# A change to a kernel

A Trainium2 kernel in Tile. Each change is traced through the code before it is run; then its result is given, and at the end why.

## The inputs

From the reference program:

~~~python
D_MODEL = 1024
BATCH = 1
SEQ = 512
DEPTH = 2
CHUNK = 64
N_MIXERS = 2
N_CONV_LAYERS = (DEPTH + 1) // 2
N_SSD_LAYERS = DEPTH // 2
N_MOD = 6
EPS = 1e-6
SC_WIDTH = 3
M_EXPAND = 2
M_D_INNER = M_EXPAND * D_MODEL
M_HEAD_DIM = 64
M_N_HEADS = M_D_INNER // M_HEAD_DIM
M_N_GROUPS = 8
M_HEADS_PER_GROUP = M_N_HEADS // M_N_GROUPS
M_D_STATE = 128
M_CONV_WIDTH = 4
M_CONV_DIM = M_D_INNER + 2 * M_N_GROUPS * M_D_STATE
M_IN_DIM = M_D_INNER + M_CONV_DIM + M_N_HEADS
SSD_CHUNK = CHUNK
D_FF = -(-8 * D_MODEL // (3 * 256)) * 256
kernel_name = "hybrid_shortconv_ssd_streaming_trunk"
_drawn_inputs = setup_inputs
def setup_inputs(seed: int = 0) -> dict:
    key = jax.random.key(seed)
    ks = jax.random.split(key, 20)
    f32 = jnp.float32
    nrm = lambda k, shape, scale: jax.random.normal(k, shape, f32) * scale
    dt_init = jnp.exp(jax.random.uniform(ks[11], (N_SSD_LAYERS, M_N_HEADS), f32,
                                         np.log(1e-3), np.log(1e-1)))
    return {
        "x": nrm(ks[0], (BATCH, SEQ, D_MODEL), 1.0),
        "c": nrm(ks[1], (BATCH, D_MODEL), 1.0),
        "ada_w": nrm(ks[2], (D_MODEL, DEPTH * N_MOD * D_MODEL), 0.5 * D_MODEL ** -0.5),
        "ada_b": nrm(ks[3], (DEPTH * N_MOD * D_MODEL,), 0.02),
        "norm_g": 1.0 + nrm(ks[4], (DEPTH, 4, D_MODEL), 0.02),
        "a_w_in": nrm(ks[5], (N_CONV_LAYERS, D_MODEL, 3 * D_MODEL), D_MODEL ** -0.5),
        "a_conv_w": nrm(ks[6], (N_CONV_LAYERS, SC_WIDTH, D_MODEL), SC_WIDTH ** -0.5),
        "a_w_out": nrm(ks[7], (N_CONV_LAYERS, D_MODEL, D_MODEL), D_MODEL ** -0.5),
        "m_w_in": nrm(ks[8], (N_SSD_LAYERS, D_MODEL, M_IN_DIM), D_MODEL ** -0.5),
        "m_conv_w": nrm(ks[9], (N_SSD_LAYERS, M_CONV_WIDTH, M_CONV_DIM), M_CONV_WIDTH ** -0.5),
        "m_conv_b": nrm(ks[10], (N_SSD_LAYERS, M_CONV_DIM), 0.02),
        "m_dt_bias": dt_init + jnp.log(-jnp.expm1(-dt_init)),
        "m_a_log": jnp.log(jax.random.uniform(ks[12], (N_SSD_LAYERS, M_N_HEADS), f32, 1.0, 16.0)),
        "m_d": 1.0 + nrm(ks[13], (N_SSD_LAYERS, M_N_HEADS), 0.1),
        "m_norm_g": 1.0 + nrm(ks[14], (N_SSD_LAYERS, M_D_INNER), 0.02),
        "m_w_out": nrm(ks[15], (N_SSD_LAYERS, M_D_INNER, D_MODEL), M_D_INNER ** -0.5),
        "f_w_in": nrm(ks[16], (DEPTH, D_MODEL, 2 * D_FF), D_MODEL ** -0.5),
        "f_w_out": nrm(ks[17], (DEPTH, D_FF, D_MODEL), D_FF ** -0.5),
    }
def setup_inputs(seed=0):
    import zlib
    import numpy as np
    out = dict(_drawn_inputs(seed))
    spreads = {}
    factors = {'norm_g': 2.715, 'm_conv_b': 8.0, 'm_d': 28.264, 'm_norm_g': 42.831}
    for name, (base, spread) in spreads.items():
        noise = np.random.default_rng([zlib.crc32(name.encode()), seed]).standard_normal(out[name].shape)
        drawn = base * np.exp(spread * noise) if base else spread * noise
        out[name] = __import__('jax').numpy.asarray(drawn.astype(out[name].dtype))
    for name, factor in factors.items():
        out[name] = (out[name] * factor).astype(out[name].dtype)
    return out
~~~

## The kernel

This version passes the check below. Parts that the changes do not touch are left out, as marked.

~~~python
from contextlib import ExitStack
import concourse.bass as bass
import concourse.tile as tile
from concourse import mybir
from concourse.masks import make_identity, make_upper_triangular
from concourse._compat import with_exitstack
F32 = mybir.dt.float32
F32R = mybir.dt.float32r
AF = mybir.ActivationFunctionType
ALU = mybir.AluOpType
AX = mybir.AxisListType
PSUM = bass.MemoryType.PSUM
DRAM = bass.MemoryType.DRAM
P = 128
T = 512
D = 1024
KD = D // P
DFF = 2816
NF = DFF // P
# ... lines 20 to 30 left out
PRODUCTS = (("A", "b11", "a11"), ("B", "b21", "a12"), ("C", "b22", "a12"), ("D", "b12", "s1"),
            ("A", "b22", "a11"), ("A", "b11", "a21"), ("A", "b21", "a22"))
@with_exitstack
def trunk_kernel(
# ... lines 35 to 37 left out
    m_conv_b, m_dt_bias, m_a_log, m_d, m_norm_g, m_w_out, f_w_in, f_w_out,
    out,
):
# ... lines 41 to 148 left out
    def ada_first(j, i, staged, cpad):
# ... lines 150 to 168 left out
        sums = small(2)
        dve.tensor_reduce(sums, pa[:, 256:512].rearrange("p (b g r) -> p b g r", b=2, r=32)[:, :, :, 0],
                          axis=AX.X, op=ADD)
        dve.tensor_add(m2, sums, b2)
# ... lines 173 to 177 left out
    def load_w(srcs, nk=KD, k0=0, later=None):
        st = wst_p.tile([P, 8, 256], F32, tag="wst", name="wst")
        o = 0
        for m, c0, n in srcs:
            dma(st[:, :nk, o:o + n], m[k0 * P:(k0 + nk) * P, c0:c0 + n].rearrange("(k p) f -> p k f", p=P))
            o += n
        res = []
        for b in range(o // P):
            w = whl_p.tile([P, 2, 8, P], F32R, tag="whl", name="whl")
            sw = st[:, :nk, b * P:(b + 1) * P]
            if later is None:
                split_w(sw, w, nk)
            else:
                later.append((lambda sw=sw, w=w: act.copy(w[:, 0, :nk, :], sw),
                              lambda sw=sw, w=w: dve.tensor_tensor(w[:, 1, :nk, :], sw,
                                                                   w[:, 0, :nk, :].bitcast(F32), SUB)))
            res.append(w)
        return res
    def load_wo(m, hf, k0, nk, later=None, stage=None):
        src = m[k0 * P:(k0 + nk) * P, hf * T:(hf + 1) * T].rearrange("(k p) f -> p k f", p=P)
# ... lines 198 to 201 left out
        for k in range(0, nk, 2):
# ... lines 203 to 208 left out
            if later is None:
                split_w(sk, w, 2)
            else:
                later.append(lambda sk=sk, w=w: split_w(sk, w, 2))
            res += [(k0 + k, w, 0), (k0 + k + 1, w, 1)]
        return res
    def load_rows(m, hf, k0, nk, stage=None):
        src = m[k0 * P:(k0 + nk) * P, hf * T:(hf + 1) * T].rearrange("(k p) f -> p k f", p=P)
# ... lines 217 to 220 left out
        else:
            raws = [stage() for _ in range(0, nk, 2)]
            for k, raw in enumerate(raws):
                dma(raw, src[:, 2 * k:2 * k + 2, :])
        def split(k, raw):
            w = whl_p.tile([P, 2, 2, T], F32R, tag="whl", name="whlo")
            split_w(raw, w, 2)
            return [(k0 + k, w, 0), (k0 + k + 1, w, 1)]
        return [lambda k=k, raw=raw: split(2 * k, raw) for k, raw in enumerate(raws)]
    def load_lead(srcs, tile4, later=None):
# ... lines 231 to 239 left out
        for b in range(o // P):
            parts = [tile4([P, 2, 4, P], F32R, "whl4") for _ in range(2)]
            for i, w in enumerate(parts):
                def op(w=w, src=st[:, 4 * i:4 * i + 4, b * P:(b + 1) * P]):
                    split_w(src, w, 4)
                if later is None:
                    op()
                else:
                    later.append(op)
# ... lines 249 to 263 left out
    def in_chunk(w, h):
        pst = mm_ps("ip")
        mm_chunk(pst, w, h)
        return pst
# ... lines 268 to 315 left out
""".split()
    LATE = 3
    def out_begin(s, w, get_act, K, gg, xn_tile, first, lead, after, stage=None, ys=None, held=None, values=(),
# ... lines 319 to 322 left out
        def mm_tiles(hf, ks, tiles, get=get_act):
            for k, wt, kk in ks:
                a = get(k)
                for t in tiles:
                    tk = slice(t * P, (t + 1) * P)
                    pst = ys[hf][t]
                    for i, (al, wl) in enumerate(((0, 0), (0, 1), (1, 0))):
# ... lines 330 to 350 left out
        class Boundary:
            def __init__(self, tail):
                self.tail = tail
# ... lines 354 to 361 left out
            def m0(self, _, t):
                mm_tiles(0, self.tail[0], [t])
            def m1a(self, _, t):
                mm_tiles(1, self.tail[1][:2], [t])
            def m1b(self, _, t):
                mm_tiles(1, self.tail[1][2:], [t])
# ... lines 368 to 468 left out
        def finish(tail=None, ws=None, hooks=()):
            if tail == ():
                return mm_tiles
            bd = Boundary(tail or [load_wo(w, 0, K - 2, 2), load_wo(w, 1, K - 4, 4)])
# ... lines 473 to 497 left out
    class Units:
        FACTORS = {"P1": ("X", 0, "A"), "P2": ("X", 4, "B"), "P3": ("S", 0, "C"), "P4": ("Z", 4, "A"),
                   "P5": ("Y", 0, "C"), "P6": ("Y", 4, "A"), "P7": ("Z", 0, "A")}
        FIRST = ("P1", "P5", "P2")
        def __init__(self, w1, h, tq, sums_w, s_tile, raw_at, gates, raw_done, count):
            self.w1, self.h, self.tq, self.sums_w = w1, h, tq, sums_w
            self.s_tile, self.raw_at, self.gates, self.raw_done, self.count = s_tile, raw_at, gates, raw_done, count
            self.staged, self.wts, self.banks, self.outs = {}, {}, {}, {}
        def cols(self, u, f, kh=None):
            c0 = u % 2 * DFF + (4 + u // 2 * 2 + f) * P
            rows = slice(0, D) if kh is None else slice(kh * T, (kh + 1) * T)
            return self.w1[rows, c0:c0 + P].rearrange("(k p) f -> p k f", p=P)
# ... lines 510 to 549 left out
        def moving(self, q, k, hl):
# ... lines 551 to 554 left out
            i = ("P5", "P6", "P7", "P4").index(q)
            return self.tq[i // 2][:, i % 2, hl, k, :]
        def product(self, u, q):
            kind, k0, r = self.FACTORS[q]
            if q in self.FIRST:
                self.banks[r, u] = (aux_ps if r == "B" else mm_ps)(f"s{r}")
            dst, w = self.banks[r, u][:, HALVES[0]], self.wts[kind, u]
            for k in range(4):
                for i, (wl, al) in enumerate(((0, 0), (0, 1), (1, 0))):
                    pe.matmul(dst, w[:, wl, k0 + k, :], self.moving(q, k, al), skip_group_check=True,
                              start=q in self.FIRST and k == 0 and i == 0, stop=k == 3 and i == 2)
# ... lines 566 to 582 left out
        def c22(self, u):
            o, (lo, hi) = self.out_of(u, 1), HALVES
            dve.scalar_tensor_tensor(o[:, hi], self.banks["A", u][:, lo], -1.0, o[:, hi], MUL, SUB)
            if u % 2 == 0:
                act.activation(o[:, hi], o[:, hi], AF.Silu)
        def c21(self, u):
            o, f, lo = self.out_of(u, 1), 5 + u // 2 * 2, HALVES[0]
            act.activation(o[:, lo], self.banks["A", u][:, lo], AF.Copy if u % 2 else AF.Silu, scale=-1.0)
            if u % 2:
                dve.tensor_mul(o, o, self.gates[f])
                self.raw_done(f)
            else:
                self.gates[f] = o
    class Values:
# ... lines 597 to 615 left out
        def sums(self, b):
            va, vb, k, (lo, hi) = self.va, self.vb[b], self.half[b], HALVES
            dve.tensor_tensor(va[:, k, hi], vb[:, :, hi], va[:, k, hi], SUB)
            dve.tensor_add(vb[:, :, hi], vb[:, :, hi], va[:, k, lo])
# ... lines 620 to 638 left out
    with ExitStack() as ph:
        sums_p, first_p = ExitStack(), ExitStack()
        gx = ph.enter_context(tc.tile_pool(name="gx", bufs=1, side="right", reuse_waits="tile"))
        ada_p.append(sums_p.enter_context(tc.tile_pool(name="adap", bufs=3, side="right", reuse_waits="tile")))
# ... lines 643 to 664 left out
        def lead_load(kp, step=2):
            st = lead_src[kp] = wst_p.tile([P, 2, 768], F32, tag="wst", name="wst_l")
            for k in range(0, 2, step):
                yield
                for i, c0 in enumerate((D, 2 * D, 0)):
# ... lines 670 to 715 left out
        def ffn_lead(i, tile4):
            w1 = f_w_in[i]
            return [lambda later=None, c0=c0: load_lead([(w1, c0, 256)], tile4, later) for c0 in (0, DFF, 256)]
        def all_of(loads):
            return lambda: [w for load in loads for w in load()]
        def ffn_after(i):
            return lambda: load_w([(f_w_in[i], DFF + 256, 256)])
        with tc.manual_schedule(engines={PE_ENGINE, mybir.EngineType.SP, mybir.EngineType.Activation,
# ... lines 724 to 793 left out
            def step(name):
# ... lines 795 to 829 left out
                elif name[:2] == "k0" and name[2] in "abc":
# ... lines 831 to 865 left out
            splits, ws, acts, us, ggs = [], [], [], {}, []
            t0 = {}
            def load_pair(p):
                jp, kind = 2 + p // 3 * 2, (1, 2, 0)[p % 3]
                ws.extend(load_w([(w_in0, kind * D + jp * P, 256)], later=splits))
            def split(k):
                for op in splits[k]:
# ... lines 873 to 923 left out
            def w_prep(i):
                w = w_c[i] = whl_p.tile([P, 2, 2, T], F32R, tag="whl", name="whlo")
                for p in range(2):
                    src = b_(PRODUCTS[i][1], p)
                    act.copy(w[:, 0, p, :], src)
                    dve.tensor_tensor(w[:, 1, p, :], src, w[:, 0, p, :].bitcast(F32), SUB)
            def a_prep(i):
                a = a_c[i] = tile4([P, 2, 2, 256], F32R, "ao")
                for p in range(2):
                    src = a_(PRODUCTS[i][2], p)
                    act.copy(a[:, 0, p, :], src)
                    dve.tensor_tensor(a[:, 1, p, :], src, a[:, 0, p, :].bitcast(F32), SUB)
            def bank(r, t):
                return ys_c["ABCD".index(r) // 2][{"A": 2, "B": 0, "C": 0, "D": 2}[r] + t]
            def product(i):
                r = PRODUCTS[i][0]
                if bank(r, 0) is None:
                    hf, t = "ABCD".index(r) // 2, {"A": 2, "B": 0, "C": 0, "D": 2}[r]
                    ys_c[hf][t:t + 2] = [(aux_ps, mm_ps)[hf](f"y{hf}{t + q}") for q in range(2)]
                for sub in range(2):
                    tk = slice(sub * P, (sub + 1) * P)
                    for p in range(2):
                        for k, (al, wl) in enumerate(((0, 0), (0, 1), (1, 0))):
                            pe.matmul(bank(r, sub), a_c[i][:, al, p, tk], w_c[i][:, wl, p, :],
                                      start=i < 4 and p == 0 and k == 0, stop=False, skip_group_check=True)
# ... lines 949 to 958 left out
            def square_begin():
                w_prep(2)
# ... lines 961 to 963 left out
            early = {7: begin_sums, 8: lambda: row_sums("a21", "a11", "a21", SUB), 9: lambda: a_prep(1),
                     10: lambda: a_prep(3), 11: lambda: a_prep(0), 12: sums_end, 13: lambda: a_prep(2),
                     14: lambda: (a_prep(4), a_prep(5)), 15: lambda: (w_prep(1), a_prep(6)), 16: lambda: (square_begin(), row_split()), 17: lambda: w_prep(0)}
            for name in OPENING.split():
                step(name)
            for p in range(2):
                load_pair(p)
# ... lines 971 to 981 left out
            tiles = []
# ... lines 983 to 985 left out
            for k in range(18):
                i, jp = k % 6, 2 + k // 6 * 2
                if k % 2 == 0 and k < 14:
                    load_pair(k // 2 + 2)
# ... lines 990 to 994 left out
                elif k == 12:
                    for p in range(2):
                        add_(b_("b12", p), b_("b11", p))
                tiles.append(in_chunk(ws[k], h))
                if i == 0 and k:
                    lows.append(gate_b(jp - 1, tiles[k - 1]))
                elif i in (1, 2):
                    gate_c(jp + i - 1, tiles[k - 1])
                elif i in (3, 4):
                    gate_v(jp + i - 3, tiles[k - 1])
                    taps(jp + i - 3)
                elif i == 5:
                    lows.append(gate_b(jp, tiles[k - 1]))
# ... lines 1008 to 1030 left out
            product(1)
            w_prep(3)
            product(2)
# ... lines 1034 to 1038 left out
            lows.append(gate_b(KD - 1, tiles[17]))
# ... lines 1040 to 1042 left out
            for p in range(2):
                add_(b_("b21", p), b_("b22", p))
                pool.tensor_tensor(b_("b11", p), b_("b22", p), b_("b11", p), SUB)
            product(0)
# ... lines 1047 to 1050 left out
            product(3)
# ... lines 1052 to 1055 left out
            w_prep(5)
            ws0 = lead[0](todo[0])
            product(4)
            for t in range(2):
                dve.tensor_tensor(pd[:, t, :], pd[:, t, :], bank("A", t), SUB)
            plain(0, row45[:1], (0, 1))
            w_prep(6)
            product(5)
            tail = [load_wo(w_out0, 0, KD - 2, 2, todo[3], ada_tile)]
            ws0 += lead[1](todo[1])
            tail.append(load_wo(w_out0, 1, KD - 4, 4, todo[4], ada_tile))
            ws0 += lead[2](todo[2])
            for t in range(2):
                dve.tensor_add(bank("C", t), bank("C", t), pd[:, t, :])
            for t in range(2):
                act.activation(less[:, t, :], bank("A", t), AF.Copy, scale=-1.0)
            plain(0, row45[1:], (0, 1))
            for op in lows + todo[0]:
                op()
            product(6)
            for t in range(2):
                dve.tensor_add(bank("D", t), bank("D", t), less[:, t, :])
            plain(0, row45, (2, 3))
            for op in todo[3] + todo[4] + todo[1] + todo[2]:
                op()
            madds = ada_begin(3)
            put_off, quarters[:] = quarters[:], []
# ... lines 1083 to 1089 stand in the diff
        s_first = [ffp.tile([P, 2, 4, P], F32R, tag="ffx", name="wss")]
        tq = [ffp.tile([P, 2, 2, 4, 256], F32R, tag="ffa", name="tq0")]
        s_first.append(ffp.tile([P, 2, 4, P], F32R, tag="ffy", name="wss"))
        tq.insert(0, sa.tile([P, 2, 2, 4, 256], F32R, tag="wxa", name="tq1"))
        sums_w = sa.tile([P, 2, 2, 4, P], F32, tag="wxb", name="sg")
        raw1 = sa.tile([P, 4, T], F32, tag="raw1", name="raw1")
        raw3, raw2 = [sa.tile([P, 4, T], F32, tag=f"raw{q}", name=f"raw{q}") for q in (3, 2)]
        s1t = sa.tile([P, NS // 2, 256], F32, tag="s1t", name="s1t")
        raw = [sa.tile([P, 4, T], F32, tag="raw0", name="raw0"), raw1, raw2, raw3]
        wx, ff4 = [], []
        def s_tile(u):
            return s_first[u] if u < 2 else ffp.tile([P, 2, 4, P], F32R, tag="ff" + "xy"[u % 2], name="wss")
        def ff_tile(f):
            if f < NS + 4:
                if not ff4:
                    ff4.append(ffp.tile([P, 4, 2, T], F32R, tag="ffa", name="ff4"))
                return ff4[0][:, f - NS]
            return ffp.tile([P, 2, T], F32R, tag="ff" + "xy"[f % 2], name=f"ff{f}")
        lead_p = []
        def tile4l(shape, dtype, name):
            return lead_p[0].tile(shape, dtype, tag="b", name=name)
        xns = []
        def xn_lead():
            xn = xns.pop(0)
            return xn[:, 0, :], xn[:, 1, :]
        ssd_lead = [lambda later, srcs=srcs: load_lead([(wm_in, c0, n) for c0, n in srcs], tile4l, later)
                    for srcs in (((DIN, P), (DIN + P, P)), ((2 * DIN, P), (2 * DIN + D, P)), ((0, P), (P, P)))]
        h, lead_ps, rest, more = begun
        acts, ws, splits, gates, lows, todo, ggs = {}, list(more), [(), ()], {}, [], [], []
        w2 = f_w_out[0]
        ys, held, bank = [[None] * 4, [None] * 4], {}, {}
        def load_pair(p):
            ws.extend(load_w([(f_w_in[0], p % 2 * DFF + (4 + p // 2 * 2) * P, 256)], later=splits))
        def gate(f, pst):
            gates[f] = t2("g")
            act.activation(gates[f], pst, AF.Silu)
# ... lines 1126 to 1136 left out
        def up(f, pst):
            g = gates[f]
            if f < NS:
                dve.tensor_mul(raw[f // 4][:, f % 4, :], pst, g)
                raw_done(f)
                return
            a = acts[f] = ff_tile(f)
            dve.tensor_mul(g, pst, g)
            act.copy(a[:, 0, :], g)
            lows.append(lambda: dve.tensor_tensor(a[:, 1, :], g, a[:, 0, :].bitcast(F32), SUB))
        def low_parts(n=None):
            while lows and n != 0:
                lows.pop(0)()
                n = None if n is None else n - 1
# ... lines 1151 to 1156 left out
        def sums(n):
            for _ in range(n):
                have = len(fins)
                next(madds, None)
                if len(fins) > have:
                    todo.append(ada_end(have))
# ... lines 1163 to 1188 left out
        at = {item: q for q, item in enumerate(seq)}
# ... lines 1190 to 1193 left out
        def plain_load(hf, k0, src):
            dma(src, w2[k0 * P:(k0 + 2) * P, hf * T:(hf + 1) * T].rearrange("(k p) f -> p k f", p=P))
            return src
        def w_prep(item):
            w = w_of[item] = whl_p.tile([P, 2, 2, T], F32R, tag="whl", name="whlo")
            if item[0] == "p":
                split_w(plain[item[1:3]], w, 2)
                return
            (i, p), _ = tiles_s[item[1]]
            name = PRODUCTS[i][1]
            if p not in w4 and name[2] == "1":
                todo_w = [(slice(0, 2), wx[p // 2][:, :, int(name[1]) - 1, :])]
            else:
                todo_w = [(q, b_(name, p + q)) for q in range(2)]
            for sl, src in todo_w:
                act.copy(w[:, 0, sl, :], src)
                dve.tensor_tensor(w[:, 1, sl, :], src, w[:, 0, sl, :].bitcast(F32), SUB)
        def a_prep(item):
            if item[0] == "p":
                return
            a = a_of[item] = ao_p[0].tile([P, 2, 2, 256], F32R, tag="ao", name="ao")
            (i, p), _ = tiles_s[item[1]]
            src = a_(PRODUCTS[i][2], p, 2)
            act.copy(a[:, 0], src)
            dve.tensor_tensor(a[:, 1], src, a[:, 0].bitcast(F32), SUB)
            if i == 0:
                dve.tensor_tensor(a_("a11", p, 2), a_("s1", p, 2), a_("a11", p, 2), SUB)
            elif i == 1:
                dve.tensor_add(a_("a12", p, 2), a_("a12", p, 2), a_("a11", p, 2))
        def product(item):
            for sub in range(2):
                for q, (i, p) in enumerate(tiles_s[item[1]]):
                    r = PRODUCTS[i][0]
                    if (r, sub) not in bank:
                        bank[r, sub] = (aux_ps if r in "AB" else mm_ps)(f"c{r}")
                        hf, t = {"B": (0, 0), "A": (0, 2), "C": (1, 0), "D": (1, 2)}[r]
                        ys[hf][t + sub] = bank[r, sub]
                        first = True
                    else:
                        first = False
                    w, a, tk = w_of[item], a_of[item], slice(sub * P, (sub + 1) * P)
                    for k, (wl, al) in enumerate(((0, 0), (1, 0), (0, 1))):
                        pe.matmul(bank[r, sub], a[:, al, q, tk], w[:, wl, q, :], start=first and k == 0,
                                  stop=False, skip_group_check=True)
        def behind(q):
            for t in range(2):
# ... lines 1240 to 1247 left out
                elif q == at["s", 6 * per - 1]:
                    held[1, 2 + t] = c22[:, t, :]
                    act.activation(c22[:, t, :], bank["A", t], AF.Copy, scale=-1.0)
            for p in range(n_s):
# ... lines 1252 to 1255 left out
                if q == 9 + p:
                    dve.tensor_tensor(b_("b11", p), b_("b22", p), b_("b11", p), SUB)
        with tc.manual_schedule(engines={PE_ENGINE, mybir.EngineType.SP, mybir.EngineType.Activation,
                                         mybir.EngineType.DVE, mybir.EngineType.Pool}):
            part_of = Units(f_w_in[0], h, tq, sums_w, s_tile, lambda f: raw[f // 4][:, f % 4, :], gates,
                            raw_done, UN1)
# ... lines 1262 to 1266 left out
            part_of.fetch(0)
            rest(0)
            gate(0, lead_ps[0])
# ... lines 1270 to 1273 left out
            sums(2)
# ... lines 1275 to 1281 left out
            for b in range(2):
                vs.sums(b)
            gate(1, lead_ps[1])
            rest(3)
            for b, k in enumerate(vs.half):
                vs.hi(1, vs.vb[b][:, :, hi_], k, -1.0)
                vs.lo(1, vs.vb[b][:, :, hi_], k, -1.0)
            rest(4)
            gate(2, lead_ps[4])
            vs.hi(2, va[:, :, hi_])
            vs.lo(2, va[:, :, hi_])
            part_of.fetch(1)
            part_of.split_x(0)
            part_of.sum_y(0)
            rest(5)
            gate(3, lead_ps[5])
            acc = [in_chunk(more[0], h)]
            up(0, lead_ps[2])
            part_of.split_y(0)
            up(1, lead_ps[3])
            acc.append(in_chunk(more[1], h))
            part_of.sum_s(0)
            part_of.split_s(0)
            vs.fours()
            up(2, acc[0])
            values = []
# ... lines 1308 to 1321 stand in the diff
                    un.c12(v)
                else:
                    up(3, acc[1])
                un.low_x(u + 1)
                if u:
                    un.product(v, "P7")
                un.keep(u, "A", 0, lo_)
                un.product(u, "P5")
                if u:
                    un.c22(v)
                low_parts(1)
                un.product(u, "P2")
                un.keep(u, "C", 1, hi_)
                if u:
                    un.product(v, "P4")
# ... lines 1337 to 1343 stand in the diff
                    un.sum_y(u + 1)
                    un.sum_s(u + 1)
                un.product(u, "P6")
                if u:
                    un.c21(v)
# ... lines 1349 to 1355 stand in the diff
                un.keep(u, "A", 0, hi_)
                if not end:
# ... lines 1358 to 1397 stand in the diff
                if half == 0:
                    st = pair_st[k] = wst_p.tile([P, 8, 256], F32, tag="wst", name="wst")
                    for i in range(2):
                        w = ws[k + i] = whl_p.tile([P, 2, 8, P], F32R, tag="whl", name="whl")
                        src = st[:, :, i * P:(i + 1) * P]
                        splits[k + i] = (lambda w=w, src=src: act.copy(w[:, 0], src),
                                         lambda w=w, src=src: dve.tensor_tensor(w[:, 1], src,
                                                                                w[:, 0].bitcast(F32), SUB))
                c0 = (k - 2) // 2 % 2 * DFF + (4 + (k - 2) // 4 * 2) * P
                dma(pair_st[k][:, 4 * half:4 * half + 4, :],
                    f_w_in[0][half * T:(half + 1) * T, c0:c0 + 256].rearrange("(k p) f -> p k f", p=P))
            for k in range(k0, last + 1):
                if k - k % 2 + 4 <= last:
                    load_pair_at(k - k % 2 + 4, k % 2)
                if k < k0 + 6:
                    for i in (0, 2):
                        x_load((k - k0) % 3, i + (k - k0) // 3)
                if k in (last - 2, last - 1):
                    xy_load(n_s - 2 + k - last + 2)
                tiles[k] = in_chunk(ws[k], h)
                for step in todo:
                    next(step, None)
                q, j = divmod(k - 3, 4)
                if j < 2:
                    gate(4 + 2 * q + j, tiles[k - 1])
                else:
                    up(2 + 2 * q + j, tiles[k - 1])
                for op in splits.get(k + 2, ()):
                    op()
                low_parts()
                sums({last - 3: 2, last - 1: 2, last: 0}.get(k, 1))
                if k == 2 * NF - 12:
                    ggs.append(make_gg(1, gg_tile))
                if k == last - 1:
# ... lines 1432 to 1437 left out
                    gotp = ph.enter_context(tc.tile_pool(name="gotp", bufs=1, side="right", reuse_waits="tile"))
                    c22 = gotp.tile([P, 2, T], F32, tag="c22", name="c22")
                if k >= last - 1:
                    w_prep(seq[k - last + 1])
                    a_prep(seq[k - last + 1])
            w_prep(seq[2])
            a_prep(seq[2])
            up(NF - 1, tiles[last])
# ... lines 1446 to 1449 left out
            for p in range(n_s):
                add_(b_("b12", p), b_("b11", p))
            w_prep(seq[3])
            low_parts()
            leads, lead_ops, tail_w = [], [], [[], []]
            tails = ((0, NF - 2), (1, NF - 4), (1, NF - 2))
            def tail_split(i):
                hf, k0 = tails[i]
                w = whl_p.tile([P, 2, 2, T], F32R, tag="whl", name="whlo")
                split_w(plain[hf, k0], w, 2)
                tail_w[hf] += [(k0 + kk, w, kk) for kk in range(2)]
            for q, item in enumerate(seq):
                if item[0] == "s":
                    product(item)
# ... lines 1464 to 1472 left out
                if q + 4 < len(seq):
                    w_prep(seq[q + 4])
                if q + 3 < len(seq):
                    a_prep(seq[q + 3])
                if q == 27:
# ... lines 1478 to 1482 left out
                    for xn, (hf, k0) in zip(xns, tails):
                        plain[hf, k0] = plain_load(hf, k0, xn)
# ... lines 1485 to 1521 left out
    with ExitStack() as ph:
# ... lines 1523 to 1605 left out
        class Group:
            def __init__(self, g):
# ... lines 1608 to 1611 left out
                self.later = []
            def split(self, i):
                for part in self.later[i]:
                    part()
            def weights(self, i):
                g, later = self.g, self.later
                if i == 0:
                    self.wx = load_w([(wm_in, DIN + g * 256, 256)], later=later)
                elif i == 1:
                    self.wbc = load_w([(wm_in, 2 * DIN + g * P, P), (wm_in, 2 * DIN + D + g * P, P)],
                                      later=later)
                else:
                    self.wz = load_w([(wm_in, g * 256, 256)], later=later)
# ... lines 1625 to 1632 left out
            def project_z(self, q, pst=None):
                if q == 0:
                    self.zs = [st1(f"zs{i}", 1) for i in range(2)]
                if pst is None:
                    pst = in_chunk(self.wz[q], h)
# ... lines 1638 to 1751 left out
            def sums(self):
                self.ssg = aux_ps("ssg")
                if self.g == NG - 1:
                    pe.matmul(self.ssg, ones, self.accg, start=True, stop=True)
                else:
                    for i in range(2):
                        pe.matmul(self.ssg, ones_r, self.sqs[:, i, :], start=i == 0, stop=i == 1)
# ... lines 1759 to 1775 left out
        def late_sums():
# ... lines 1777 to 1789 left out
            for i, q0 in enumerate(sets):
# ... lines 1791 to 1833 left out
        def w_rows():
# ... lines 1835 to 1837 left out
            for p in range(NPS):
                add_(b_("b12", p), b_("b11", p))
# ... lines 1840 to 1845 left out
        def w_prep(i):
            w = w_of[i] = whl_p.tile([P, 2, 2, T], F32R, tag="whl", name="whlo")
            for p in range(NPS):
                src = b_(PRODUCTS[i][1], p)
                act.copy(w[:, 0, p, :], src)
                dve.tensor_tensor(w[:, 1, p, :], src, w[:, 0, p, :].bitcast(F32), SUB)
        def a_prep(i, tile):
            a = a_of[i] = tile([P, 2, NPS, 256], F32R, "ao")
            for p in range(NPS):
                src = a_(PRODUCTS[i][2], p)
                act.copy(a[:, 0, p, :], src)
                dve.tensor_tensor(a[:, 1, p, :], src, a[:, 0, p, :].bitcast(F32), SUB)
        def ys_tile(shape, dtype, name):
            return ysp.tile(shape, dtype, tag="ys", name=name)
        def product(i):
            r = PRODUCTS[i][0]
            for sub in range(2):
                bank, tk = ys_out["ABCD".index(r) // 2][{"A": 2, "B": 0, "C": 0, "D": 2}[r] + sub], \
                    slice(sub * P, (sub + 1) * P)
                for p in range(NPS):
                    for k, (al, wl) in enumerate(((0, 0), (0, 1), (1, 0))):
                        pe.matmul(bank, a_of[i][:, al, p, tk], w_of[i][:, wl, p, :],
                                  start=i < 4 and p == 0 and k == 0, stop=False, skip_group_check=True)
        def out_bank(r, t):
            return ys_out["ABCD".index(r) // 2][{"A": 2, "B": 0, "C": 0, "D": 2}[r] + t]
        def sums(dst, x, y, op):
            for p in range(NPS):
                dve.tensor_tensor(a_(dst, p), a_(x, p), a_(y, p), op)
        with tc.manual_schedule(engines={PE_ENGINE, mybir.EngineType.Activation, mybir.EngineType.DVE}):
# ... lines 1875 to 1887 left out
            nxt.later[1][0]()
            next(dts)
            nxt.later[1][1]()
# ... lines 1891 to 1910 left out
            nxt.later[2][0]()
            next(convs[2])
            nxt.later[2][1]()
# ... lines 1914 to 1954 left out
            cur.sums()
            for g in range(1, NG - 1):
# ... lines 1957 to 1963 left out
                nxt.later[3][0]()
# ... lines 1965 to 1968 left out
                nxt.later[3][1]()
                nxt.weights(2)
                nxt.later[4][0]()
# ... lines 1972 to 1980 left out
                nxt.later[4][1]()
                nxt.later[5][0]()
# ... lines 1983 to 1990 left out
                if nn:
                    nn.weights(0)
                    nn.later[0][0]()
# ... lines 1994 to 1998 left out
                nxt.later[5][1]()
# ... lines 2000 to 2002 left out
                if nn:
                    nn.later[0][1]()
# ... lines 2005 to 2009 left out
                else:
                    ys_out[0] = [mm_ps(f"y0{t}") for t in range(2)]
                    w_prep(1)
                    a_prep(1, ys_tile)
                nxt.project_z(1)
                cur.sums()
# ... lines 2016 to 2021 left out
            def between():
                for op in ops[-4:]:
                    op()
                product(1)
# ... lines 2026 to 2048 left out
            sums("s1", "a21", "a22", SUB)
            rows_1 += load_rows(wm_out, 1, 4, 4)
            w_prep(3)
            a_prep(3, ys_tile)
            w_prep(0)
            cur.step_cc()
            next(parts[0])
            a_prep(0, ys_tile)
# ... lines 2057 to 2068 left out
            sums("a21", "a11", "a21", SUB)
            sums("a11", "s1", "a11", SUB)
            sums("a12", "a12", "a11", ADD)
            w_prep(2)
            a_prep(2, ys_tile)
# ... lines 2074 to 2076 left out
            product(3)
            cur.sums()
# ... lines 2079 to 2082 left out
            product(0)
            for op in next(parts[1]):
                op()
            w_prep(4)
            a_prep(4, ys_tile)
# ... lines 2088 to 2091 left out
            product(2)
# ... lines 2093 to 2098 left out
            product(4)
# ... lines 2100 to 2102 left out
            for p in range(NPS):
                dve.tensor_tensor(b_("b11", p), b_("b22", p), b_("b11", p), SUB)
            w_prep(5)
            a_prep(5, ys_tile)
# ... lines 2107 to 2109 left out
            product(5)
            w_prep(6)
            a_prep(6, ys_tile)
# ... lines 2113 to 2125 left out
            product(6)
            for t in range(2):
                dve.tensor_add(out_bank("D", t), out_bank("D", t), less[:, t, :])
            tail = [ends[0][0]()]
# ... lines 2130 to 2136 left out
            tail.append([w for part in ends[1] for w in part()])
            for op in todo[4:]:
                op()
            begun = parts[2](tail, leads)
    with ExitStack() as ph:
# ... lines 2142 to 2144 left out
        w1, w2 = f_w_in[1], f_w_out[1]
# ... lines 2146 to 2152 left out
        unit_of = {p: i for i, u in enumerate(units) for p in u}
# ... lines 2154 to 2156 left out
        def w2_tile(i):
            n = len(units[i])
            if i < 3:
                t = fb.tile([P, n, 2, D], F32, tag=f"w2t{i}", name=f"w2t{i}")
            else:
                t = wst_p.tile([P, 1, 2, D], F32, tag="wst", name="w2s")
            rows_of[i] = (t[:, :, 0, :], t[:, :, 1, :])
        def w2_load(i, *names):
            u = units[i]
            for name in names:
                r, c = int(name[1]) - 1, int(name[2]) - 1
                dma(b_(i, name), w2_rows(u[0], len(u))[:, :, r, c * T:(c + 1) * T])
# ... lines 2169 to 2171 left out
        def a_(name, p, n=1):
            if name == "s1":
                return s1t[:, p:p + n, :]
            c = int(name[2]) - 1
            v = raw[:, 2 * p:2 * (p + n), :].rearrange("p (i c) t -> p i c t", c=2)
            return v[:, :, c, slice(0, 256) if name[1] == "1" else slice(256, T)]
        def gate(f, pst):
            gates[f] = t2("g")
            act.activation(gates[f], pst, AF.Silu)
        pending = []
        def raw_done(f):
            if f % 4 == 3:
                p, n = f // 2 - 1, 2
            elif f == NF - 1:
                p, n = f // 2, 1
            else:
                return
            pending.append(lambda: dve.tensor_tensor(a_("s1", p, n), a_("a21", p, n), a_("a22", p, n), SUB))
            pending.append(lambda: dve.tensor_tensor(a_("a21", p, n), a_("a11", p, n), a_("a21", p, n), SUB))
        def s13(n=1):
            for op in pending[:n]:
                op()
            del pending[:n]
# ... lines 2195 to 2201 stand in the diff
        split_x, split_y, split_z, split_s = part_of.split_x, part_of.split_y, part_of.split_z, part_of.split_s
        sum_y, sum_s, wts = part_of.sum_y, part_of.sum_s, part_of.wts
        c11, c12, c21, c22 = part_of.c11, part_of.c12, part_of.c21, part_of.c22
        even = list(range(NP))
        odd = [4, 0, 1, 2, 3] + list(range(5, NP))
        turns = [odd if i in (1, 3) else even for i in range(7)]
        parts = []
        for run in ((0, 1, 2, 3, 4), (5,), (6,)):
            steps = [(i, p) for i in run for p in turns[i]]
            parts += [steps[k:k + 2] for k in range(0, len(steps), 2)]
        NT = len(parts)
        w_of, a_of = {}, {}
        def w_prep(n):
            w = whl_p.tile([P, 2, 2, T], F32R, tag="whl", name="whlo")
            part = parts[n]
            us = {unit_of[p] for _, p in part}
            if len(us) == 1 and len(part) == 2:
                todo = [(slice(0, 2), b_(us.pop(), PRODUCTS[part[0][0]][1]))]
            else:
                todo = [(slice(q, q + 1), b_(unit_of[p], PRODUCTS[i][1])[:, units[unit_of[p]].index(p):][:, :1])
                        for q, (i, p) in enumerate(part)]
            for sl, srcw in todo:
                act.copy(w[:, 0, sl, :], srcw)
                dve.tensor_tensor(w[:, 1, sl, :], srcw, w[:, 0, sl, :].bitcast(F32), SUB)
            w_of[n] = w
        def a_prep(n):
            a = fo.tile([P, 2, 2, 256], F32R, tag="ao", name="ao")
            part = parts[n]
            if len(part) == 2 and part[0][0] == part[1][0] and part[1][1] == part[0][1] + 1:
                todo = [(slice(0, 2), part[0], 2)]
            else:
                todo = [(slice(q, q + 1), st, 1) for q, st in enumerate(part)]
            for sl, (i, p), m in todo:
                srca = a_(PRODUCTS[i][2], p, m)
                act.copy(a[:, 0, sl, :], srca)
                dve.tensor_tensor(a[:, 1, sl, :], srca, a[:, 0, sl, :].bitcast(F32), SUB)
            for _, (i, p), m in todo:
                if i == 0:
                    dve.tensor_tensor(a_("a11", p, m), a_("s1", p, m), a_("a11", p, m), SUB)
                elif i == 1:
                    dve.tensor_add(a_("a12", p, m), a_("a12", p, m), a_("a11", p, m))
            a_of[n] = a
        bank = {}
        def products(tiles):
            for sub in range(2):
                for n in tiles:
                    for q, (i, p) in enumerate(parts[n]):
# ... lines 2249 to 2254 left out
                        for k, (hl, al) in enumerate(((0, 0), (1, 0), (0, 1))):
                            pe.matmul(bank[r][sub], a[:, al, q, tk], w[:, hl, q, :],
                                      start=first and k == 0, stop=last and k == 2, skip_group_check=True)
        with tc.manual_schedule(engines={PE_ENGINE, mybir.EngineType.SP, mybir.EngineType.Activation,
                                         mybir.EngineType.DVE, mybir.EngineType.Pool}):
            def t1(i):
                add_(b_(i, "b12"), b_(i, "b11"))
            def t3(p):
                i = unit_of[p]
                q = units[i].index(p)
                dve.tensor_tensor(b_(i, "b11", q), b_(i, "b22", q), b_(i, "b11", q), SUB)
# ... lines 2266 to 2275 left out
            gate(0, lead_ps[0])
# ... lines 2277 to 2287 left out
            for b, k in enumerate(vs.half):
                vs.sums(b)
                vs.hi(1, vb[b][:, :, HI], k, -1.0)
            gate(1, lead_ps[1])
            vs.hi(2, va[:, :, HI])
            rest(3)
            for b, k in enumerate(vs.half):
                vs.lo(1, vb[b][:, :, HI], k, -1.0)
            vs.lo(2, va[:, :, HI])
            fetch(1)
            rest(4)
            gate(2, lead_ps[4])
            split_x(0)
            sum_y(0)
            rest(5)
            gate(3, lead_ps[5])
            acc = in_chunk(more[0], h)
            up(0, lead_ps[2])
            split_y(0)
            up(1, lead_ps[3])
            acc2 = in_chunk(more[1], h)
            sum_s(0)
            split_s(0)
            up(2, acc)
            t_four(0)
            for u in range(UN):
                v = u - 1
                last = u == UN - 1
                if u + 2 <= UN:
# ... lines 2317 to 2323 stand in the diff
                    c12(v)
                else:
                    t_four(1)
                    up(3, acc2)
                part_of.low_x(u + 1)
                if u:
                    product(v, "P7")
                keep(u, "A", 0, LO)
                product(u, "P5")
                if u:
                    c22(v)
                    s13()
                product(u, "P2")
                keep(u, "C", 1, HI)
                if u:
                    product(v, "P4")
                c11(u)
                split_z(u)
                if not last:
                    sum_y(u + 1)
                    sum_s(u + 1)
                product(u, "P6")
                if u:
                    c21(v)
# ... lines 2348 to 2354 stand in the diff
                keep(u, "A", 0, HI)
                if not last:
                    split_s(u + 1)
            u = UN - 1
            w2_tile(0)
            w2_load(0, "b11", "b21")
# ... lines 2361 to 2395 stand in the diff
                rows_of[i] = (ht[2 * (i - 5)], ht[2 * (i - 5) + 1])
            late = range(5, len(units))
            for i in late:
                w2_load(i, "b11")
            w2_load(3, "b21")
            w2_load(4, "b21")
            for i in late:
                w2_load(i, "b21")
            for i in (1, 3, 4, *late):
                w2_load(i, "b22", "b12")
            for n in (2, 3):
                w_prep(n)
            a_prep(2)
            for i in (0, 2, 1, *range(3, len(units))):
                t1(i)
            st = [{"s2": small(2), "s1": small(1), "b1": small(1)} for _ in range(4)]
            spare = {n: rows_of[i][0][:, 0, T:] for n, i in
                     (("junk", 3), ("gg0", 5), ("gg1", 6), ("c22_0", 7), ("c22_1", 8))}
            gg = (spare["gg0"], spare["gg1"])
            got = {}
            def square(t, part, src):
                act.activation(spare["junk"], src, AF.Square, accum_out=st[t]["s2"][:, part:part + 1])
            def mean(t):
# ... lines 2419 to 2430 left out
            def behind(n):
# ... lines 2432 to 2465 left out
                for i, u in enumerate(units):
# ... lines 2467 to 2473 left out
            for n in range(NT - 3):
# ... lines 2475 to 2485 left out
                if n + 4 < NT:
                    w_prep(n + 4)
                if n + 3 < NT:
                    a_prep(n + 3)
# ... lines 2490 to 2507 left out
_INS = ['x', 'c', 'ada_w', 'ada_b', 'norm_g', 'a_w_in', 'a_conv_w', 'a_w_out', 'm_w_in', 'm_conv_w',
        'm_conv_b', 'm_dt_bias', 'm_a_log', 'm_d', 'm_norm_g', 'm_w_out', 'f_w_in', 'f_w_out']
_OUTS = [((1, 512, 1024), 'float32')]
def kernel(**inputs):
# ... lines 2512 to 2522 left out
    for i, (shape, dtype) in enumerate(_OUTS):
# ... lines 2524 to 2530 left out
~~~

## The check

Each version is built for the chip and then run in the instruction-level simulator with its race detector on. The run must end, and the outputs must be finite and agree with the reference within bounds. A version can fail by a data race, a semaphore race, a deadlock, NaN or inf, wrong values, a read of memory that it has not written, or a refusal by the build. The simulator fills memory that was never written with NaN and refuses most reads of bytes that still belong to an earlier tile. Tile gives a tile its slot at its first write; tiles of one tag take their slots in the order in which the code first writes them, while other ready work may be reordered; a deadlock over slots is found when the kernel is built.

## Change 1, to the kernel above

~~~diff
--- before.py
+++ after.py
@@ -1083,7 +1083,7 @@
             begun = parts[2](tail, ws0, {"lo0_7": (madds, madds), "lo1_3": (madds,)})
             quarters[:] = put_off
         first_p.close()
-        UN1 = 12
+        UN1 = 13
         ffp = ph.enter_context(tc.tile_pool(name="ffp", bufs=1, reuse_waits="tile"))
         st_p = ExitStack()
         sa = st_p.enter_context(tc.tile_pool(name="sa", bufs=1, reuse_waits="tile"))
@@ -1308,14 +1308,14 @@
             finish = out_begin(1, w2, lambda k: acts[k], NF, ggs, xn_lead, "aux", None,
                                lambda: None, ys=ys, held=held, values=values)[2]
             plain_tiles = finish(())
-            un, fu, pp = part_of, 4 + UN1, UN1 + 2
+            un, fu, pp = part_of, 3 + UN1, UN1 + 1
             for u in range(UN1):
                 v = u - 1
                 end = u == UN1 - 1
                 if not end:
                     un.fetch(u + 2)
                 else:
-                    more_n = load_w([(f_w_in[0], (fu + 1) * P, P), (f_w_in[0], DFF + fu * P, P)], later=splits)
+                    more_n = load_w([(f_w_in[0], DFF + (fu + 1) * P, P)], later=splits)
                 un.product(u, "P1")
                 un.high_x(u + 1)
                 if u:
@@ -1337,7 +1337,7 @@
                 un.c11(u)
                 for step in todo:
                     next(step, None)
-                if u and u % 2 == 0:
+                if u and (u % 2 == 0 or u > 6):
                     sums(1)
                 un.split_z(u)
                 if not end:
@@ -1349,7 +1349,6 @@
                 if end:
                     for op in splits[2]:
                         op()
-                    more_n += load_w([(f_w_in[0], DFF + (fu + 1) * P, P)], later=splits)
                 else:
                     un.split_y(u + 1)
                 un.product(u, "P3")
@@ -1358,40 +1357,30 @@
                     un.split_s(u + 1)
             u = UN1 - 1
             load_pair(pp)
+            load_pair(pp + 1)
             tiles = [in_chunk(un.wts["X", UN1], h)]
             un.c12(u)
+            sums(2)
+            un.product(u, "P7")
+            un.c22(u)
             for op in splits[3]:
                 op()
-            un.product(u, "P7")
-            gate(fu, tiles[0])
-            sums(2)
+            un.product(u, "P4")
+            up(fu, tiles[0])
+            un.c21(u)
             tiles.append(in_chunk(more_n[0], h))
-            un.c22(u)
+            low_parts(1)
             for op in splits[4]:
                 op()
-            un.product(u, "P4")
-            gate(fu + 1, tiles[1])
-            sums(2)
-            load_pair(pp + 1)
-            tiles.append(in_chunk(more_n[1], h))
-            un.c21(u)
-            for op in splits[5]:
-                op()
-            up(fu, tiles[2])
-            sums(2)
-            tiles.append(in_chunk(more_n[2], h))
-            for op in splits[6]:
-                op()
-            low_parts(1)
             sums(2)
             wx01 = sa.tile([P, 2, 2, 2, T], F32, tag="wxa", name="w2x")
             wx += [wx01[:, 0], wx01[:, 1], sa.tile([P, 2, 2, T], F32, tag="wxb", name="w2x")]
             low_parts()
-            tiles = {2 + 2 * UN1 + 3: tiles[3]}
+            k0 = 4 + 2 * UN1
+            tiles = {k0 - 1: tiles[1]}
             last = 2 * NF - 7
-            k0 = 2 + 2 * UN1 + 4
             ws = {k0 + i: w for i, w in enumerate(ws[2:])}
-            splits = {k0 + i: op for i, op in enumerate(splits[5:])}
+            splits = {k0 + i: op for i, op in enumerate(splits[3:])}
             todo_w, todo_s = [], []
             pair_st = {}
             def load_pair_at(k, half):
@@ -2195,7 +2184,7 @@
         def up(f, pst):
             dve.tensor_mul(raw[:, f, :], pst, gates[f])
             raw_done(f)
-        UN = 16
+        UN = 17
         part_of = Units(w1, h, tq, sums_w, lambda u: fo.tile([P, 2, 4, P], F32R, tag="ao", name="wss"),
                         lambda f: raw[:, f, :], gates, raw_done, UN)
         fetch, product, keep = part_of.fetch, part_of.product, part_of.keep
@@ -2317,7 +2306,7 @@
                     fetch(u + 2)
                 elif last:
                     tail = []
-                    n12 = load_w([(w1, 21 * P, P), (w1, DFF + 20 * P, P)], later=tail)
+                    n12 = load_w([(w1, DFF + 21 * P, P)], later=tail)
                 product(u, "P1")
                 part_of.high_x(u + 1)
                 if u:
@@ -2348,7 +2337,6 @@
                 if last:
                     for op in tail[0]:
                         op()
-                    n3 = load_w([(w1, DFF + 21 * P, P)], later=tail)
                 else:
                     split_y(u + 1)
                 product(u, "P3")
@@ -2361,35 +2349,26 @@
             w2_tile(2)
             w2_load(2, "b11", "b21", "b22", "b12")
             w2_load(0, "b22", "b12")
+            w2_tile(3)
+            w2_load(3, "b11")
             tiles = [in_chunk(wts["X", UN], h)]
             c12(u)
-            for op in tail[1]:
-                op()
             product(u, "P7")
-            gate(20, tiles[0])
-            tiles.append(in_chunk(n12[0], h))
+            up(20, tiles[0])
             c22(u)
-            for op in tail[2]:
-                op()
+            a_prep(0)
+            w_prep(0)
             product(u, "P4")
-            gate(21, tiles[1])
             w2_tile(1)
             w2_load(1, "b11")
-            w2_tile(3)
-            w2_load(3, "b11")
-            tiles.append(in_chunk(n12[1], h))
-            c21(u)
-            a_prep(0)
-            w_prep(0)
-            tiles.append(in_chunk(n3[0], h))
-            s13(2)
-            up(20, tiles[2])
             w2_tile(4)
             w2_load(4, "b11")
             w2_load(1, "b21")
+            tiles.append(in_chunk(n12[0], h))
+            c21(u)
             a_prep(1)
             w_prep(1)
-            up(21, tiles[3])
+            up(21, tiles[1])
             s13(2)
             ht = [hp.tile([P, 1, D], F32, tag=f"h{j}", name=f"w2h{j}") for j in range(KD)]
             for i in range(5, len(units)):
~~~

### Trace

**Step 1. The diff, hunk by hunk.**
- `UN1 = 12` becomes 13. This is the number of partial-product units in the first FFN, passed to `Units(..., UN1)`.
- `fu, pp` become `3 + UN1, UN1 + 1`. The last trip's `more_n` loads one 128-column block instead of two.
- `sums(1)` also runs at odd u above 6.
- The third `more_n` load goes.
- The first tail is rewritten: order of P7, c22, P4, c21; one `up`, no `gate`; `load_pair(pp + 1)` moved up; new `k0`, `tiles` and `splits[3:]`. Tags touched include wst, whl, ffa and t2 (the tiles of `t2("g")`), and the mm banks.
- `UN = 16` becomes 17 in the second FFN. `n12` is one block and `n3` goes.
- The second tail is rewritten: `tail[1]` and `tail[2]` go, `up(20)` moves, `a_prep(0)` and `w_prep(0)` move, `w2_tile(3)` moves, and one of the two `s13(2)` calls goes.

**Step 2. Columns in the first FFN.** `cols` gives `u % 2 * DFF + (4 + u // 2 * 2 + f) * P`. The old last unit, 11, is the up half of blocks 14 and 15. The new unit 12 is the gate half of 16 and 17. `fu` = 3 + 13 = 16. `wts["X", 13]` is read as the whole column block for f = 0: DFF + 16·P, the up projection of 16. `up(fu, tiles[0])` therefore gets the right operand. `more_n` is DFF + 17·P, the up projection of 17. `pp` = 14 in both versions, so `load_pair(14)` and `load_pair(15)` bring gate 18/19 and up 18/19.

**Step 3. Do the list indices still line up?** `splits` begins `[(), ()]`. The entry for `more_n` is 2, pair 14 is 3 and 4, pair 15 is 5 and 6. Entries 2, 3 and 4 run before the loop. `k0` = 4 + 26 = 30, as before (2 + 24 + 4), and `splits[3:]` maps to 30..33. The loop at k = 30 runs `splits.get(32)`, entry 5. `ws[2:]` maps the four blocks to 30..33. At k = 30, divmod(27, 4) = (6, 3), so `up(17, tiles[29])` runs, and `tiles[29]` is `tiles[1]`, the up projection of 17. The map holds.

**Step 4. Gates 16 and 17.** `c21(12)` takes the even branch, `self.gates[f] = o`, with f = 5 + 12 = 17, after Silu. `c22` applies Silu to the other half. Gate 16 comes from c11 and c12, whose lines are left out. The printed even and odd branches of c21 and the earlier even units give the pattern, and `un.c12(u)` precedes `up(fu, ...)`. Nothing printed contradicts it.

**Step 5. Tag ffa, bufs=1.** `up(16)` first writes `ff4` with `act.copy(a[:, 0, :], g)`. Its slot holds `tq0`, which is `tq[1]` after the insert and is read by P7 and P4. Both `un.product(u, "P7")` and `un.product(u, "P4")` stand before `up`. The copy can wait on those matmuls without blocking them.

**Step 6. Banks and weights in this tail.** Bank A of unit 12 goes P7, `c22`, P4, `c21`, the same sequence the loop uses for v. Two `in_chunk` tiles replace four, so fewer mm tiles are taken. On whl, the split before P4 has Z, `more_n[0]` and the new block live, against at least as many before. `load_pair(pp + 1)` waits on SP for a wst slot freed by splits of blocks already loaded. No cycle appears.

**Step 7. Does `madds` advance equally?** Old: u = 2, 4, 6, 8, 10 give 5, and four `sums(2)` give 8, 13 in all. New: u = 2, 4, 6, 7, 8, 9, 10, 11, 12 give 9, and two `sums(2)` give 4, again 13. The bodies of `madds` and `ada_end` are partly left out, so their bank use at the new times cannot be closed further.

**Step 8. Columns in the second FFN.** Unit 16 is the gate half of 20 and 21. `wts["X", 17]` is up 20 and `n12[0]` is up 21, split by `tail[0]` in the last trip. `up(20, tiles[0])` follows `c12(16)`; `up(21, tiles[1])` follows `c21(16)`, which sets `gates[21]`. Values of raw[20] and raw[21] are sound.

**Step 9. Who drains `pending` now?** `raw_done` appends two closures when f % 4 == 3 and when f == 21: first s1 = a21 − a22, then a21 = a11 − a21. `s13(n)` runs the first n in order and deletes them.

Old count: f = 3 in trip 0; f = 7, 11, 15 from `c21(3)`, `c21(7)`, `c21(11)` in trips 4, 8, 12. The single `s13()` per trip drains all eight by trip 14. f = 19 came from `c21(15)` in the tail, drained by the first `s13(2)`. f = 21 came from `up(21)`, drained by the second.

New count: unit 15's `c21(v)` moves into trip 16. In that trip `s13()` stands right after `c22(v)`, ahead of `c21(v)`, and finds an empty list. So the tail starts with two entries (p = 8, 9). `c21(16)` is even and adds none, and `up(20)` returns without adding. `up(21)` adds two for p = 10. The only remaining call is `s13(2)`, which pops the two entries of p = 8, 9. The two of p = 10 stay in the list.

**Step 10. Is p = 10 read?** NP follows NF // 2 = 11, as `even = list(range(NP))` with f = 21 giving p = 10 requires. The steps for i = 0 are p = 0..10, then i = 1 starts with 4, so `parts[5]` = [(0, 10), (1, 4)]. `a_prep(5)`, issued by `a_prep(n + 3)` at n = 2, runs `dve.tensor_tensor(a_("a11", p, m), a_("s1", p, m), a_("a11", p, m), SUB)` with p = 10. `a_("s1", 10)` is `s1t[:, 10:11, :]`. Its only printed writer is the closure left in `pending`. The later products using s1 and a21 for p = 10 are also wrong.

Lines 2432–2465 and 2475–2485 are left out and might call `s13`, but the earlier version had nothing left to drain by then. Whether hidden lines use that slice of `s1t` as scratch is not shown.

**Step 11. The other moves of the second tail.** `a_prep(0)` reads p = 0, 1, drained long before. `a_prep(1)` reads a11 and s1 of p = 2, 3, also drained. `w_prep(0)` and `w_prep(1)` use units whose `b11` rows were requested earlier; Tile orders the DMA before the read. These close.

**Step 12. Weighing.** The first FFN's renumbering is consistent. The second loses one drain while the number of queued closures stays the same, and this holds on every schedule. The first consequence should be the read of `s1t` slice 10 in `a_prep(5)`, bytes never written. NaN in the output would be the next form, and finite wrong values the form if the slice had held scratch. The forecast is a read of unwritten memory.

Verdict before the run: it reads memory that it has not written, or goes out of bounds (chance of passing: 6 in 100).

### Result

The version read memory that it had not written, or went out of bounds.

~~~text
RuntimeError: Attempt to read data for sbuf tensor s1t_9498 (id: 1020) accessed memory that's potentially conflicting with
  - whl4_8943 (line 1814, id: 940)
~~~

## Trying a fix

Steps 9 and 10 found this fault. The message's `s1t_9498` is the second FFN's `s1t`, whose slice for p = 10 stays unwritten; `whl4_8943`, from line 1814, last owned those bytes. The lone `s13(2)` after `up(21, tiles[1])` must drain four closures.

~~~diff
--- before.py
+++ after.py
@@ -2370,5 +2370,5 @@
             w_prep(1)
             up(21, tiles[1])
-            s13(2)
+            s13(4)
             ht = [hp.tile([P, 1, D], F32, tag=f"h{j}", name=f"w2h{j}") for j in range(KD)]
             for i in range(5, len(units)):
~~~

The list holds p = 8 and 9 from f = 19 and p = 10 from f = 21, four closures in all, so `s13(4)` empties it in queue order before `a_prep(4)` and `a_prep(5)` read those slices. No tile or bank is added. The remaining risk is a second fault behind this one in either rewritten tail, partly in left-out lines. The first FFN's order already got through the build. Chance of passing: 85 in 100.

The patched version passed the check.

The run confirms that `s13(4)` drains the queue in time and cures the fault in the simulator's check; the patched version was not run on a chip. The change keeps all its parts, including the single drain call. The patch adds only the two subtractions for p = 10; those for p = 8, 9 still stand behind `up(21, tiles[1])` in DVE order. The hunks passed together, and no run tested one alone.

## Why change 1 failed

The deciding rule is the code's own: `s13(n)` issues the first n closures of `pending`, and an instruction whose closure is never called does not exist, so Tile has nothing to order the read behind. Before the change two `s13(2)` calls, one after the producer at f = 19 and one after that at f = 21, emptied the list. A chip would be harmed: the missing instructions leave stale data in the products for p = 10 (not run).

The trace in hindsight. The forecast was right, and steps 9 and 10 decided it; both hold. Steps 4, 6 and 7 leaned in part on left-out lines (c11 and c12, live weight slots, the bodies of `madds`). The patched version keeps those first-FFN edits, so its pass settles those doubts for the simulator. The failing run also settles step 10's doubt: no left-out line drained p = 10 before the read, or wrote scratch there first.

To carry over. When a loop bound moves the producer of queued closures across the fixed drain calls, or a drain goes with a removed tail, count the closures queued and popped up to the first read of what they write.
